# A change to a kernel

A Trainium2 kernel in Tile for eight cores. Each change is traced through the code before it is run; then its result is given, and at the end why.

## The inputs

From the reference program:

~~~python
D_MODEL = 1024
BATCH = 1
SEQ = 256
DEPTH = 1
HEAD_DIM = 64
N_HEADS_NA = 8
N_HEADS_DIL = 8
D_NA = N_HEADS_NA * HEAD_DIM
D_DIL = N_HEADS_DIL * HEAD_DIM
D_MIX = D_NA + D_DIL
GRID_W = 64
NA_ROWS_MAX = 8
NA_COLS = 16
DIL_CONFIGS = ((128, 1), (512, 4), (2048, 16))
Q_BLOCK = 128
PEER_HEADS = 8
PEER_NKEYS = 128
PEER_N = PEER_NKEYS * PEER_NKEYS
PEER_DKEY = 256
PEER_TOPK = 16
PEER_TOKEN_BLOCK = 128
EPS = 1e-6
kernel_name = "hybrid_na_dilated_peer_block"
_drawn_inputs = setup_float32
def setup_float32(seed: int = 0) -> dict:
    key = jax.random.key(0)
    ks = jax.random.split(key, 16)
    f32 = jnp.float32
    L, D = DEPTH, D_MODEL
    def nrm(k, shape, std):
        return jax.random.normal(k, shape, f32) * std
    return {
        "x": nrm(ks[0], (BATCH, SEQ, D), 1.0),
        "c": nrm(ks[1], (BATCH, D), 1.0),
        "ada_w": nrm(ks[2], (L, D, 6 * D), 0.5 * D ** -0.5),
        "ada_b": nrm(ks[3], (L, 6 * D), 0.01),
        "norm1_g": 1.0 + nrm(ks[4], (L, D), 0.02),
        "w_in": nrm(ks[5], (L, D, 3 * D_MIX), D ** -0.5),
        "na_rpb": nrm(ks[6], (L, N_HEADS_NA, 2 * NA_ROWS_MAX - 1, 2 * NA_COLS - 1), 0.1),
        "out_norm_na_g": 1.0 + nrm(ks[7], (L, D_NA), 0.02),
        "out_norm_dil_g": 1.0 + nrm(ks[8], (L, D_DIL), 0.02),
        "w_out": nrm(ks[9], (L, D_MIX, D), D_MIX ** -0.5),
        "norm2_g": 1.0 + nrm(ks[10], (L, D), 0.02),
        "peer_wq": nrm(ks[11], (L, D, PEER_HEADS * PEER_DKEY), D ** -0.5),
        "peer_subkeys": nrm(ks[12], (L, 2, PEER_NKEYS, PEER_DKEY // 2), (PEER_DKEY // 2) ** -0.5),
        "peer_u": nrm(ks[13], (L, PEER_N, D), D ** -0.5),
        "peer_v": nrm(ks[14], (L, PEER_N, D), 1.0),
        "final_g": 1.0 + nrm(ks[15], (D,), 0.02),
    }
def setup_float32(seed=0):
    import zlib
    import numpy as np
    out = dict(_drawn_inputs(seed))
    spreads = {}
    factors = {'norm1_g': 4.169,
     'na_rpb': 2.865,
     'out_norm_na_g': 69.623,
     'out_norm_dil_g': 71.765,
     'final_g': 23.04,
     'norm2_g': 17.964}
    for name, (base, spread) in spreads.items():
        noise = np.random.default_rng([zlib.crc32(name.encode()), seed]).standard_normal(out[name].shape)
        drawn = base * np.exp(spread * noise) if base else spread * noise
        out[name] = __import__('jax').numpy.asarray(drawn.astype(out[name].dtype))
    for name, factor in factors.items():
        out[name] = (out[name] * factor).astype(out[name].dtype)
    return out
def setup_inputs():
    return {k: jnp.asarray(v).astype(jnp.bfloat16) for k, v in setup_float32(0).items()}
~~~

## The kernel

This version passes the check below. Parts that the changes do not touch are left out, as marked.

~~~python
from contextlib import ExitStack
import numpy as np
import ml_dtypes
import concourse.bass as bass
import concourse.tile as tile
from concourse import mybir
F32 = mybir.dt.float32
F16 = mybir.dt.float16
BF16 = mybir.dt.bfloat16
I32 = mybir.dt.int32
U16 = mybir.dt.uint16
AF = mybir.ActivationFunctionType
OP = mybir.AluOpType
AX = mybir.AxisListType
GROUPS = [list(range(8))]
NEG = -1.0e30
EPS = 1e-6
def input_shard_spec():
    eight = ("core_a", "core_b", "hbm")
    return {
        "c": (None, eight),
        "ada_w": (None, eight, None),
        "na_rpb": (None, eight, None, None),
        "peer_wq": (None, None, eight),
    }
def _bias_table():
    bf = ml_dtypes.bfloat16
    pos = np.arange(256)
    dist = np.abs(pos[:, None] - pos[None, :])
    mult = (dist <= 64) * 1.0 + (dist % 4 == 0) + (dist % 16 == 0)
# ... lines 31 to 34 left out
    hi = dil.astype(bf)
    lo = np.where(dil > -1e29, dil - hi.astype(np.float32), 0.0).astype(bf)
# ... lines 37 to 42 left out
def kernel(tc, ins, outs):
# ... lines 44 to 46 left out
    pid = nc.partition_id()
    v, s, g, pe, sy = nc.vector, nc.scalar, nc.gpsimd, nc.tensor, nc.sync
    ET = mybir.EngineType
    def after(inst, dep, why="bulk load behind an exchange"):
        tc.add_manual_dep(inst.ins, dep.ins.name,
                          mybir.DependencyInfo(mybir.DependencyClass.Sync, mybir.DependencyReason.DATA), reason=why)
        return inst
    with ExitStack() as st:
        cst = st.enter_context(tc.sbuf_pool(name="cst", bufs=1))
        big = st.enter_context(tc.sbuf_pool(name="big", bufs=1))
        wk = st.enter_context(tc.sbuf_pool(name="wk", bufs=1))
        rot = st.enter_context(tc.sbuf_pool(name="rot", bufs=2))
        upl = st.enter_context(tc.sbuf_pool(name="upl", bufs=5))
        pst = st.enter_context(tc.psum_pool(name="pst", bufs=2))
        psm = st.enter_context(tc.psum_pool(name="psm", bufs=2))
        psg = st.enter_context(tc.psum_pool(name="psg", bufs=2))
        st.enter_context(tc.manual_schedule(engines={ET.PE, ET.Activation, ET.DVE, ET.SP}))
        def exchange(dst, src, **pat):
            with tc.collective(replica_groups=GROUPS, shared_outs=[dst], sems=1) as cc:
                (recv,) = cc.sems
                inc = cc.remote_dma_broadcast_einops(dst, src, remote_sem=recv, **pat)
                cc.wait_inc(recv, inc, acquire=[dst])
        def exchanges(items):
            with tc.collective(replica_groups=GROUPS, shared_outs=[i[0] for i in items], sems=len(items)) as cc:
                incs = [cc.remote_dma_broadcast_einops(d, x, remote_sem=sem, **pat)
                        for (d, x, pat), sem in zip(items, cc.sems)]
                for (d, x, pat), sem, inc in zip(items, cc.sems, incs):
                    cc.wait_inc(sem, inc, acquire=[d])
        s.preload_act_table_set("natural_log_exp_and_others")
        ct = cst.tile([128, 1], BF16, name="ct")
        sy.dma_start(out=ct[:], in_=ins["c"].rearrange("o p -> p o"))
        xown = cst.tile([32, 1024], BF16, name="xown")
        sy.dma_start(out=xown[:], in_=ins["x"][0, bass.ds(pid * 32, 32), :])
        adaw = big.tile([128, 6144], BF16, name="adaw", tag="adaw")
        adsrc = ins["ada_w"][0]
        sy.dma_start(out=adaw[:, 0:2048], in_=adsrc[:, 0:2048])
        win = big.tile([128, 8, 6, 64], BF16, name="win", tag="r3")
        wsrc = ins["w_in"].rearrange("o (k p) (c n) -> p (o k) c n", p=128, n=512)
        def load_win(a):
            return [sy.dma_start(out=win[:, :, 2 * a + b, :], in_=wsrc[:, :, 3 * b + a, bass.ds(pid * 64, 64)])
                    for b in range(2)]
        load_win(0)
        dif = cst.tile([128, 128], I32, name="dif")
        g.iota(dif[:], pattern=[[1, 128]], base=0, channel_multiplier=-1)
        sumi = cst.tile([128, 128], I32, name="sumi")
        g.iota(sumi[:], pattern=[[1, 128]], base=0, channel_multiplier=1)
        vrow = cst.tile([80, 128], BF16, name="vrow")
        g.dma_start(out=vrow[0:48, :], in_=ins["ada_b"].rearrange("o (k p) -> (o k) p", p=128))
        g.dma_start(out=vrow[48:56, :], in_=ins["norm1_g"].rearrange("o (k p) -> (o k) p", p=128))
        zero = cst.tile([128, 512], BF16, name="zero")
        v.memset(zero[:], 0.0)
        def warm(n):
            wp = psg.tile([128, 512], F32, name="wp", tag="g")
            for _ in range(n):
                pe.matmul(wp[:], lhsT=zero[:, 0:128], rhs=zero[:], start=True, stop=True)
        warm(5)
        identb = cst.tile([128, 128], BF16, name="identb")
        v.tensor_scalar(out=identb[:], in0=dif[:], scalar1=0, scalar2=None, op0=OP.is_equal)
        ident16 = cst.tile([128, 128], F16, name="ident16")
        v.tensor_copy(out=ident16[:], in_=identb[:])
        ones = cst.tile([128, 128], BF16, name="ones")
        v.memset(ones[:], 1.0 / 1024)
        epst = cst.tile([128, 1], F32, name="epst")
        v.memset(epst[:], EPS)
        g.dma_start(out=vrow[56:64, :], in_=ins["norm2_g"].rearrange("o (k p) -> (o k) p", p=128))
        g.dma_start(out=vrow[64:72, :], in_=ins["final_g"].rearrange("(k p) -> k p", p=128))
        g.dma_start(out=vrow[72:80, 0:64], in_=ins["out_norm_na_g"].rearrange("o (k p) -> (o k) p", p=64))
        g.dma_start(out=vrow[72:80, 64:128], in_=ins["out_norm_dil_g"].rearrange("o (k p) -> (o k) p", p=64))
        iota7 = cst.tile([128, 128], I32, name="iota7")
        g.iota(iota7[:], pattern=[[1, 128]], base=0, channel_multiplier=0)
        code = cst.tile([128, 78], I32, name="code")
        g.iota(code[:, 0:32], pattern=[[1, 32]], base=0, channel_multiplier=0)
        g.iota(code[:, 32:42], pattern=[[16, 2], [1, 5]], base=32, channel_multiplier=0)
        g.iota(code[:, 42:78], pattern=[[16, 12], [1, 3]], base=64, channel_multiplier=0)
        iotaA = cst.tile([128, 16, 16], F16, name="iotaA")
        g.iota(iotaA[:], pattern=[[1, 16], [0, 16]], base=0, channel_multiplier=0,
               allow_small_or_imprecise_dtypes=True)
        sg = cst.tile([128, 1], F32, name="sg")
# ... lines 125 to 128 left out
        sc16 = cst.tile([128, 1], F16, name="sc16")
        v.tensor_tensor(out=sc16[:], in0=sg[:], in1=ct[:], op=OP.mult)
        def rpow(dst, ss):
            t = rot.tile(list(ss.shape), F32, name="lnt")
            s.activation(out=t[:], in_=ss, func=AF.Ln, bias=epst[0:ss.shape[0], :])
            s.activation(out=dst, in_=t[:], func=AF.Exp, scale=-0.5)
        def over_t(ap, n=8):
            return ap.unsqueeze(2).broadcast_to([128, n, 32])
        def over_k(ap, n=8):
            return ap.unsqueeze(1).broadcast_to([128, n, 32])
        def colsum(ps, src, weights, ks):
            sq = rot.tile([128, len(ks), 32], BF16, name="sq")
            s.activation(out=sq[:], in_=src, func=AF.Square)
            for i, k in enumerate(ks):
                pe.matmul(ps[:], lhsT=weights[:], rhs=sq[:, i, :], start=(k == 0), stop=(k == 7))
        xoT = pst.tile([128, 8, 32], BF16, name="xoT", tag="t")
        for k in range(8):
            pe.transpose(xoT[:, k, :], xown[:, 128 * k:128 * k + 128], identb[0:32, 0:32])
        xTs = wk.tile([128, 8, 32], F32, name="xTs")
        cs1 = psm.tile([128, 32], F32, name="cs1", tag="m")
        colsum(cs1, xoT[:], ones, range(8))
        v.tensor_copy(out=xTs[:], in_=xoT[:])
        r0 = wk.tile([128, 32], F32, name="r0")
        rpow(r0[:], cs1[:])
        xnT = wk.tile([128, 8, 32], F16, name="xnT")
        v.tensor_tensor(out=xnT[:], in0=xTs[:], in1=over_k(r0[:]), op=OP.mult)
        xall = big.tile([128, 8, 8, 32], F16, name="xall", tag="r1")
        x_exchange = (xall[:].rearrange("p r c t -> p r (c t)"), xnT[:].rearrange("p c t -> p (c t)"),
                      dict(repeat="R p f -> S p R f"))
        v.tensor_scalar(out=sumi[:], in0=sumi[:], scalar1=127, scalar2=None, op0=OP.bitwise_and)
        flip = cst.tile([128, 128], BF16, name="flip")
        v.tensor_scalar(out=flip[:], in0=sumi[:], scalar1=63, scalar2=None, op0=OP.is_equal)
        blk = cst.tile([128, 128], BF16, name="blk")
        v.memset(blk[:], 0.0)
        v.memset(blk[0:64, 0:64], 1.0 / 512)
        v.memset(blk[64:128, 64:128], 1.0 / 512)
        vps = pst.tile([128, 80], BF16, name="vps", tag="t")
        pe.transpose(vps[:], vrow[:], identb[0:80, 0:80])
        vec = cst.tile([128, 80], F32, name="vec")
        def modulate(lo, n):
            ps = psm.tile([128, n], F32, name="mps", tag="m")
            for f in range(n):
                fc = 128 * (lo + f)
                pe.matmul(ps[:, f:f + 1], lhsT=adaw[:, fc:fc + 128], rhs=sc16[:], start=True, stop=True)
            mine = wk.tile([128, n], F32, name="mymod%d" % lo)
            got = v.tensor_copy(out=mine[:], in_=ps[:])
            parts = wk.tile([128, 8, n], F32, name="mod8_%d" % lo)
            return got, parts, (parts[:], mine[:], dict(repeat="R p f -> S p R f"))
        def mod_sum(dst, parts, lo, n):
            v.tensor_reduce(out=dst, in_=parts[:].rearrange("p r f -> p f r"), axis=AX.X, op=OP.add)
            return v.tensor_tensor(out=dst, in0=dst, in1=vec[:, lo:lo + n], op=OP.add)
        got_my, parts1, m_exchange = modulate(0, 16)
        exchanges([x_exchange, m_exchange])
        v.tensor_copy(out=vec[:], in_=vps[:])
        warm(8)
        iotaT = cst.tile([128, 128, 16], F16, name="iotaT")
        g.iota(iotaT[:], pattern=[[1, 128], [0, 16]], base=0, channel_multiplier=0,
               allow_small_or_imprecise_dtypes=True)
        rpb = cst.tile([128, 6, 64], BF16, name="rpb")
        rh = ins["na_rpb"].rearrange("a b c d -> (a b c d)")
        first = load_win(1)
        after(first[0], got_my)
        for half in range(2):
            src = bass.AP(rh.tensor, (5 - half) * 31 - 48, [[1, 64], [31, 6], [1, 64]])
            sy.dma_start(out=rpb[64 * half:64 * half + 64, :, :], in_=src)
        bias = big.tile([128, 1088], U16, name="bias", tag="bias")
        sy.dma_start(out=bias[:], in_=tbias[bass.ds(pid * 128, 128), :])
# ... lines 196 to 199 left out
        subk = cst.tile([128, 2, 128], BF16, name="subk")
        sy.dma_start(out=subk[:], in_=ins["peer_subkeys"].rearrange("o q n d -> n (o q) d"))
        sy.dma_start(out=adaw[:, 2048:5120], in_=adsrc[:, 2048:5120])
        wout = big.tile([128, 8, 1024], BF16, name="wout", tag="wout")
        wo = ins["w_out"].rearrange("o (h k p) n -> h p (o k) n", h=2, p=64)
        def load_wout(j):
            return [sy.dma_start(out=wout[64 * h:64 * h + 64, :, 256 * j:256 * j + 256],
                                 in_=wo[h][:, :, 256 * j:256 * j + 256]) for h in range(2)]
        for j in range(3):
            load_wout(j)
        modA = cst.tile([128, 16], F32, name="modA")
        mod_sum(modA[:], parts1, 0, 16)
        A1 = cst.tile([128, 8], F32, name="A1")
        v.scalar_tensor_tensor(out=A1[:], in0=modA[:, 8:16], scalar=1.0, in1=vec[:, 48:56], op0=OP.add, op1=OP.mult)
        hT = big.tile([128, 8, 256], F16, name="hT", tag="r2")
        for k in range(8):
            o = hT[:, k, :].rearrange("p (r t) -> p r t", t=32)
            if k % 3 != 1:
                v.tensor_scalar(out=o, in0=xall[:, :, k, :], scalar1=A1[:, k:k + 1],
                                scalar2=modA[:, k:k + 1], op0=OP.mult, op1=OP.add)
            else:
                s.activation(out=o, in_=xall[:, :, k, :], func=AF.Identity,
                             scale=A1[:, k:k + 1], bias=modA[:, k:k + 1])
        rpbm = cst.tile([128, 6, 64], BF16, name="rpbm")
        v.tensor_tensor(out=rpbm[:], in0=rpb[:], in1=namask.unsqueeze(1).broadcast_to([128, 6, 64]), op=OP.add)
        sps = [[(psm if h == 0 else psg).tile([128, 256], F32, name="sp%d%d" % (h, b), tag="s" if h == 0 else "g")
                for b in range(2)] for h in range(2)]
        pps = [psm.tile([128, 256], F32, name="pp%d" % j, tag="m") for j in range(2)]
        qk = [wk.tile([128, 256], F16, name="qk%d" % j) for j in range(2)]
        vv = wk.tile([128, 2, 128], F16, name="vv")
        oT = wk.tile([128, 256], F16, name="oT")
        def project(j):
            for k in range(8):
                pe.matmul(pps[j][:], lhsT=win[:, k, 2 * j:2 * j + 2, :].rearrange("p a b -> p (a b)"), rhs=hT[:, k, :],
                          start=(k == 0), stop=(k == 7))
            if j == 0:
                s.activation(out=qk[0][:], in_=pps[0][:], func=AF.Copy, scale=0.125)
            else:
                v.tensor_copy(out=qk[1][:], in_=pps[1][:])
        v_evac = [pst.tile([128, 128], F32, name="ppv", tag="t") for _ in range(2)]
        def project_v(b):
            for k in range(8):
                pe.matmul(v_evac[b][:], lhsT=hT[:, k, 128 * b:128 * b + 128],
                          rhs=win[:, k, 4:6, :].rearrange("p a b -> p (a b)"), start=(k == 0), stop=(k == 7))
# ... lines 244 to 248 left out
        for b in range(2):
            pe.matmul(sps[1][b][:], lhsT=identb[:], rhs=bhi[:, b, :], start=True, stop=False)
            pe.matmul(sps[1][b][:], lhsT=identb[:], rhs=blo[:, b, :], start=False, stop=False)
        for h in range(2):
            for b in range(2):
                pe.matmul(sps[h][b][:], lhsT=qk[0][64 * h:64 * h + 64, 128 * b:128 * b + 128],
                          rhs=qk[1][64 * h:64 * h + 64, :], start=False, stop=True)
        for b in range(2):
            project_v(b)
        _, parts2, m2_exchange = modulate(16, 24)
        ps_, sms = {}, {}
        for h in range(2):
            for b in range(2):
                mx = wk.tile([128, 1], F32, name="mx%d%d" % (h, b))
                v.tensor_reduce(out=mx[:], in_=sps[h][b][:], axis=AX.X, op=OP.max, negate=True)
                p = wk.tile([128, 256], F16, name="p%d%d" % (h, b))
                sm = wk.tile([128, 1], F32, name="sm%d%d" % (h, b))
                s.activation(out=p[:], in_=sps[h][b][:], func=AF.Exp, bias=mx[:], accum_out=sm[:])
                ps_[h, b], sms[h, b] = p, sm
        ops = psm.tile([128, 256], F32, name="ops", tag="m")
        for h in range(2):
            ptp = pst.tile([128, 2, 256], F16, name="ptp", tag="t")
            for b in range(2):
                p, sm = ps_[h, b], sms[h, b]
                v.reciprocal(out=sm[:], in_=sm[:])
                v.tensor_scalar(out=p[:], in0=p[:], scalar1=sm[:], scalar2=None, op0=OP.mult)
                if h == 0:
                    v.tensor_copy(out=vv[:, b, :], in_=v_evac[b][:])
                for kb in range(2):
                    pe.transpose(ptp[:, kb, 128 * b:128 * b + 128], p[:, 128 * kb:128 * kb + 128], ident16[:])
            pT = wk.tile([128, 2, 256], F16, name="pT%d" % h)
            if h == 0:
                s.activation(out=pT[:], in_=ptp[:], func=AF.Copy)
            else:
                v.tensor_copy(out=pT[:, 0, :], in_=ptp[:, 0, :])
                s.activation(out=pT[:, 1, :], in_=ptp[:, 1, :], func=AF.Copy)
            for kb in range(2):
                pe.matmul(ops[64 * h:64 * h + 64, :], lhsT=vv[:, kb, 64 * h:64 * h + 64], rhs=pT[:, kb, :],
                          start=(kb == 0), stop=(kb == 1))
        got_o = v.tensor_copy(out=oT[:], in_=ops[:])
        cat = wk.tile([128, 8, 32], F16, name="cat")
        exchanges([m2_exchange, (cat[:], oT[:], dict(rearrange="R p (S t) -> S p R t"))])
        for d in load_wout(3)[:1]:
            after(d, got_o)
        wq = big.tile([128, 8, 256], BF16, name="wq", tag="wq")
        sy.dma_start(out=wq[:], in_=ins["peer_wq"].rearrange("o (k p) n -> p (o k) n", p=128))
        Uq = [upl.tile([128, 4, 1024], BF16, name="uq") for _ in range(4)]
        us = ins["peer_u"].rearrange("o (a b) d -> a (o b) d", a=128)
        vs = ins["peer_v"].rearrange("o (a b) d -> a (o b) d", a=128)
        bulk = []
        def load_rows(dst, src, il, dep=None):
            d = sy.dma_start(out=dst[:, il % 4, :], in_=src[:, pid * 16 + il, :] if False else src[:, bass.ds(pid * 16 + il, 1), :])
            if dep is not None:
                after(d, dep)
            if len(bulk) >= 3:
                after(d, bulk[-3], "paced bulk load")
            bulk.append(d)
        for il in range(3):
            load_rows(Uq[il // 4], us, il)
        catg = wk.tile([128, 8, 32], F16, name="catg")
        v.tensor_tensor(out=catg[:], in0=cat[:], in1=over_t(vec[:, 72:80]), op=OP.mult)
        cs2 = psg.tile([128, 32], F32, name="cs2", tag="g")
        colsum(cs2, cat[:], blk, range(8))
        modB = cst.tile([128, 24], F32, name="modB")
        mod_sum(modB[:], parts2, 16, 24)
        G1, SH2, SC2 = modB[:, 0:8], modB[:, 8:16], modB[:, 16:24]
        A2 = cst.tile([128, 8], F32, name="A2")
        v.scalar_tensor_tensor(out=A2[:], in0=SC2, scalar=1.0, in1=vec[:, 56:64], op0=OP.add, op1=OP.mult)
        SH2b = cst.tile([128, 8, 32], F16, name="SH2b")
        v.tensor_copy(out=SH2b[:], in_=over_t(SH2))
        r1 = wk.tile([128, 32], F16, name="r1")
        rpow(r1[:], cs2[:])
        catn = wk.tile([128, 8, 32], F16, name="catn")
        v.tensor_tensor(out=catn[:], in0=catg[:], in1=over_k(r1[:]), op=OP.mult)
        xnew = wk.tile([128, 8, 32], F32, name="xnew")
        h2a = wk.tile([128, 8, 32], F16, name="h2a")
        cs3 = psg.tile([128, 32], F32, name="cs3", tag="g")
        yps = [psm.tile([128, 4, 32], F32, name="yps%d" % j, tag="s") for j in range(2)]
# ... lines 327 to 337 left out
        r2 = wk.tile([128, 32], F16, name="r2")
        rpow(r2[:], cs3[:])
        v.tensor_tensor(out=h2a[:], in0=h2a[:], in1=over_k(r2[:]), op=OP.mult)
        h2o = wk.tile([128, 8, 32], F16, name="h2o")
        got_h = v.tensor_tensor(out=h2o[:], in0=h2a[:], in1=SH2b[:], op=OP.add)
        h2T = wk.tile([128, 8, 256], F16, name="h2T")
# ... lines 344 to 346 left out
        for il in range(3, 16):
            load_rows(Uq[il // 4], us, il, got_h if il == 3 else None)
        Vq = []
        def load_v(i):
            t = upl.tile([128, 4, 1024], BF16, name="uq")
            for il in range(4 * i, 4 * i + 4):
                load_rows(t, vs, il)
            Vq.append(t)
        UT = big.tile([128, 16, 8, 128], BF16, name="UT")
        gl = big.tile([128, 16, 256], F16, name="gl")
        done_t = [0]
        def u_transposes(ev, upto):
            while done_t[0] < upto:
                il = done_t[0]
                done_t[0] += 1
                for hf in range(2):
                    ut = pst.tile([128, 4, 128], BF16, name="ut", tag="t")
                    for c in range(4):
                        cc_ = 4 * hf + c
                        pe.transpose(ut[:, c, :], Uq[il // 4][:, il % 4, 128 * cc_:128 * cc_ + 128], identb[:])
                    if ev[hf] == "v":
                        v.tensor_copy(out=UT[:, il, 4 * hf:4 * hf + 4, :], in_=ut[:])
                    else:
                        s.activation(out=UT[:, il, 4 * hf:4 * hf + 4, :], in_=ut[:], func=AF.Copy)
                if il % 4 == 3 and il // 4 < 3:
                    load_v(il // 4 + 1)
        def a_block(il):
            ap_ = psm.tile([128, 256], F32, name="ap", tag="m")
            for c in range(8):
                pe.matmul(ap_[:], lhsT=UT[:, il, c, :], rhs=h2v[:, c], start=(c == 0), stop=(c == 7))
            s.activation(out=gl[:, il, :], in_=ap_[:], func=AF.Gelu)
        load_v(0)
        skT = cst.tile([128, 2, 128], BF16, name="skT")
        skp = pst.tile([128, 2, 128], BF16, name="skp", tag="t")
# ... lines 381 to 384 left out
        qT = wk.tile([128, 2, 256], F16, name="qT")
        for q in range(2):
            pp = psm.tile([128, 256], F32, name="pq", tag="m")
# ... lines 388 to 391 left out
            if q == 0:
                s.activation(out=o, in_=i, func=AF.Copy)
            else:
                v.tensor_copy(out=o, in_=i)
        scp = psm.tile([128, 2, 2, 128], F32, name="scp", tag="s")
        for q in range(2):
            for b in range(2):
                pe.matmul(scp[:, q, b, :], lhsT=qT[:, q, 128 * b:128 * b + 128], rhs=skT[:, q, :], start=True, stop=True)
        def route():
            scs = wk.tile([128, 4, 128], I32, name="scs")
            v.scalar_tensor_tensor(out=scs[:], in0=scp[:].rearrange("p q b n -> p (q b) n").bitcast(I32), scalar=-128,
                                   in1=iota7[:].unsqueeze(1).broadcast_to([128, 4, 128]),
                                   op0=OP.bitwise_and, op1=OP.bitwise_or)
            top = wk.tile([128, 2, 2, 16], F32, name="top")
            topf = top[:].rearrange("p q b a -> p (q b) a")
            x0 = scs[:].bitcast(F32)
            x1 = wk.tile([128, 4, 128], F32, name="x1")
# ... lines 409 to 414 left out
            tix = wk.tile([128, 4, 16], I32, name="tix")
            v.tensor_scalar(out=tix[:], in0=topf.bitcast(I32), scalar1=127, scalar2=None, op0=OP.bitwise_and)
            tixb = wk.tile([128, 4, 16, 16], F16, name="tixb")
            s.activation(out=tixb[:], in_=tix[:].unsqueeze(3).broadcast_to([128, 4, 16, 16]), func=AF.Copy)
            cand = wk.tile([128, 2, 78], F32, name="cand")
            for (o, a0, na, nb) in ((0, 0, 2, 16), (32, 2, 2, 5), (42, 4, 12, 3)):
                v.tensor_tensor(out=cand[:, :, o:o + na * nb].rearrange("p b (x y) -> p b x y", y=nb),
                                in0=top[:, 0, :, a0:a0 + na].unsqueeze(3).broadcast_to([128, 2, na, nb]),
                                in1=top[:, 1, :, 0:nb].unsqueeze(2).broadcast_to([128, 2, na, nb]), op=OP.add)
            ci = cand[:].bitcast(I32)
            v.scalar_tensor_tensor(out=ci, in0=ci, scalar=-256, in1=code[:].unsqueeze(1).broadcast_to([128, 2, 78]),
                                   op0=OP.bitwise_and, op1=OP.bitwise_or)
            best = wk.tile([128, 2, 16], F32, name="best")
            c1 = wk.tile([128, 2, 78], F32, name="c1")
# ... lines 429 to 431 left out
                v.match_replace(out=c1[:, b], in_to_replace=best[:, b, 0:8], in_values=cand[:, b], imm_value=-3.0e38)
            for b in range(2):
                v.max(out=best[:, b, 8:16], in_=c1[:, b])
            ge = wk.tile([128, 2, 16], F32, name="ge")
            v.tensor_tensor(out=ge[:], in0=best[:], in1=best[:, :, 0:1].broadcast_to([128, 2, 16]), op=OP.subtract)
            s.activation(out=ge[:], in_=ge[:], func=AF.Tanh, scale=0.5)
            pa = wk.tile([128, 2, 2, 16], I32, name="pa")
            bi = best[:].bitcast(I32)
            v.tensor_scalar(out=pa[:, 0], in0=bi, scalar1=4, scalar2=15, op0=OP.logical_shift_right,
                            op1=OP.bitwise_and)
            v.tensor_scalar(out=pa[:, 1], in0=bi, scalar1=15, scalar2=None, op0=OP.bitwise_and)
            paf = wk.tile([128, 4, 16], F16, name="paf")
            v.tensor_copy(out=paf[:], in_=pa[:].rearrange("p q b j -> p (q b) j"))
            gd = wk.tile([128, 2, 16], F32, name="gd")
            v.tensor_scalar(out=gd[:], in0=ge[:], scalar1=-1.0, scalar2=1.0, op0=OP.mult, op1=OP.add)
            eq = wk.tile([128, 4, 16, 16], F16, name="eq")
            v.tensor_tensor(out=eq[:], in0=paf[:].unsqueeze(2).broadcast_to([128, 4, 16, 16]),
                            in1=iotaA[:].unsqueeze(1).broadcast_to([128, 4, 16, 16]), op=OP.is_equal)
            v.reciprocal(out=gd[:], in_=gd[:])
            v.tensor_tensor(out=eq[:], in0=eq[:], in1=tixb[:], op=OP.mult)
            v.scalar_tensor_tensor(out=ge[:], in0=ge[:], scalar=1.0, in1=gd[:], op0=OP.add, op1=OP.mult)
            v.tensor_tensor(out=eq[:, :, 0:8], in0=eq[:, :, 0:8], in1=eq[:, :, 8:16], op=OP.add)
            gz = wk.tile([128, 2], F32, name="gz")
            v.tensor_reduce(out=gz[:], in_=ge[:], axis=AX.X, op=OP.add)
# ... lines 456 to 458 left out
            pk = wk.tile([128, 2, 3, 16], F16, name="pk")
# ... lines 460 to 464 left out
        def send_route(pk):
            pkp = pst.tile([48, 256], F16, name="pkp", tag="t")
            for b in range(2):
                pe.transpose(pkp[:, 128 * b:128 * b + 128], pk[:, b].rearrange("p a b -> p (a b)"), ident16[:])
            pks = wk.tile([48, 8, 2, 16], F16, name="pks")
            v.tensor_copy(out=pks[:], in_=pkp[:].rearrange("p (b s t) -> p s b t", b=2, s=8))
            rt = wk.tile([128, 3, 32], F16, name="rt")
            exchange(rt[:], pks[:].rearrange("p s b t -> p (s b t)"),
                     rearrange="R (k j) (S t) -> S (R j) k t", sizes=dict(k=3))
            return [rt[:, :, 16 * b:16 * b + 16] for b in range(2)]
        ohs = big.tile([128, 2, 2, 128, 16], F16, name="ohs", tag="wout")
        def one_hots(b, rt):
            idx = [rt[:, k, :].unsqueeze(1).broadcast_to([128, 128, 16]) for k in range(3)]
            v.tensor_tensor(out=ohs[:, b, 0], in0=idx[0], in1=iotaT[:], op=OP.is_equal)
            lo = rot.tile([128, 16], F16, name="lo")
            loi = rot.tile([128, 16], I32, name="loi")
            v.tensor_copy(out=loi[:], in_=rt[:, 1, :])
            v.tensor_scalar(out=loi[:], in0=loi[:], scalar1=15, scalar2=None, op0=OP.bitwise_and)
            v.tensor_copy(out=lo[:], in_=loi[:])
            hi = rot.tile([128, 16], F16, name="hi")
            v.tensor_tensor(out=hi[:], in0=rt[:, 1, :], in1=lo[:], op=OP.subtract)
            eh = rot.tile([128, 8, 16], F16, name="eh")
            v.tensor_tensor(out=eh[:], in0=hi[:].unsqueeze(1).broadcast_to([128, 8, 16]),
                            in1=iotaT[:, 0:128:16, :], op=OP.is_equal)
            v.tensor_tensor(out=eh[:], in0=eh[:], in1=rt[:, 2, :].unsqueeze(1).broadcast_to([128, 8, 16]), op=OP.mult)
            el = rot.tile([128, 16, 16], F16, name="el")
            v.tensor_tensor(out=el[:], in0=lo[:].unsqueeze(1).broadcast_to([128, 16, 16]), in1=iotaA[:], op=OP.is_equal)
            v.tensor_tensor(out=ohs[:, b, 1].rearrange("p (h l) t -> p h l t", l=16),
                            in0=eh[:].unsqueeze(2).broadcast_to([128, 8, 16, 16]),
                            in1=el[:].unsqueeze(1).broadcast_to([128, 8, 16, 16]), op=OP.mult)
        def gate_matrix(b, ev):
            gs = big.tile([128, 128, 16], F16, name="gs%d" % b, tag="r%d" % b)
            for tq in range(4):
                gp = psg.tile([128, 4, 128], F32, name="gp", tag="g")
                for tl in range(4):
                    t = 4 * tq + tl
                    pe.matmul(gp[:, tl, :], lhsT=ohs[:, b, 0, :, t], rhs=ohs[:, b, 1, :, t], start=True, stop=True)
                o, i = gs[:, :, 4 * tq:4 * tq + 4], gp[:].rearrange("p t x -> p x t")
                if ev[tq] == "v":
                    v.tensor_copy(out=o, in_=i)
                else:
                    s.activation(out=o, in_=i, func=AF.Copy)
            gr = big.tile([128, 8, 16, 16], F16, name="gr%d" % b, tag="r%d" % (2 + b))
            exchange(gr[:].rearrange("p r i t -> p r (i t)"), gs[:].rearrange("p x t -> p (x t)"),
                     rearrange="R p (S f) -> S p R f")
            return gr
        W = big.tile([128, 16, 256], F16, name="W")
        Wv = W[:].rearrange("p i (r h t) -> p i r h t", h=2, t=16)
        glv = gl[:].rearrange("p i (r h t) -> p i r h t", h=2, t=16)
        def weigh(iq, b, gr):
            sl = slice(4 * iq, 4 * iq + 4)
            v.tensor_tensor(out=Wv[:, sl, :, b, :], in0=gr[:, :, sl, :].rearrange("p r i t -> p i r t"),
                            in1=glv[:, sl, :, b, :], op=OP.mult)
        pk = route()
        for il in range(5):
            a_block(il)
            u_transposes("ss", il + 4)
        rts = send_route(pk)
        one_hots(0, rts[0])
        a_block(5)
        u_transposes("ss", 9)
        a_block(6)
        u_transposes("ss", 10)
        a_block(7)
        one_hots(1, rts[1])
        gr0 = gate_matrix(0, "ssss")
        u_transposes("ss", 11)
        a_block(8)
        u_transposes("ss", 12)
        a_block(9)
        gr1 = gate_matrix(1, "svsv")
        u_transposes("sv", 13)
        for iq in range(2):
            weigh(iq, 0, gr0)
# ... lines 539 to 554 left out
        sy.dma_start(out=adaw[:, 5120:6144], in_=adsrc[:, 5120:6144])
        _, parts3, m3_exchange = modulate(40, 8)
        exchanges([m3_exchange])
        G2 = cst.tile([128, 8], F32, name="G2")
        xf = wk.tile([128, 8, 32], F32, name="xf")
        xg = wk.tile([128, 8, 32], BF16, name="xg")
        cs4 = psg.tile([32, 1], F32, name="cs4", tag="g")
        fp = pst.tile([32, 1024], BF16, name="fp", tag="t")
        pieces = ((0, 4), (4, 6), (6, 8))
        reds = []
        def finish(ph):
# ... lines 566 to 570 left out
            sq = rot.tile([128, n, 32], BF16, name="sqf")
# ... lines 572 to 577 left out
        for ph, (c0, c1) in enumerate(pieces):
            n = c1 - c0
            ypart = wk.tile([128, 8, n, 32], BF16, name="ypart%d" % ph)
            for c in range(c0, c1):
                yp = psm.tile([128, 256], F32, name="yp", tag="m")
# ... lines 583 to 592 left out
            yred = wk.tile([128, 32 * n], BF16, name="yred%d" % ph)
# ... lines 594 to 603 left out
        r3 = wk.tile([32, 1], F32, name="r3")
        rpow(r3[:], cs4[:])
        halves = []
        for hf in range(2):
            sl = slice(512 * hf, 512 * hf + 512)
            fo = wk.tile([32, 512], BF16, name="fo%d" % hf)
# ... lines 610 to 613 left out
            fall = big.tile([32, 8, 512], BF16, name="fall%d" % hf, tag=("adaw", "wout")[hf])
            halves.append((fall[:], fo[:], dict(repeat="R p f -> S p R f")))
        exchanges(halves)
        for hf in range(2):
# ... lines 618 to 620 left out
~~~

## The check

Each version is built for the chip and then run in the instruction-level simulator with its race detector on. The run must end, and the outputs must be finite and agree with the reference within bounds. A version can fail by a data race, a semaphore race, a deadlock, NaN or inf, wrong values, a read of memory that it has not written, or a refusal by the build. The simulator fills memory that was never written with NaN and refuses most reads of bytes that still belong to an earlier tile. Tile gives a tile its slot at its first write; tiles of one tag take their slots in the order in which the code first writes them, while other ready work may be reordered; a deadlock over slots is found when the kernel is built. The race detector takes semaphore waits and drains, with what follows from them, as order. Queue order serves between TensorE's matmuls and transposes, except in the row-tile case below; on another engine it does not order a compute instruction's write after an earlier compute instruction's read, whatever the distance. It also counts as data races, when nothing orders them, two engines on one PSUM bank and 32-partition quadrant, reads included; two matmuls from different row tiles of one tiling mode into one bank and quadrant; and two Pool instructions in which different Q7 cores both read or both write the same 16 partitions, the cores being counted from each operand's start partition. A wait on an engine's compute instruction covers its earlier compute instructions. Most reads of SBUF or PSUM bytes last written under another tensor's name are refused, padding included.

## Change 1, to the kernel above

~~~diff
--- before.py
+++ after.py
@@ -18,6 +18,7 @@
 def input_shard_spec():
     eight = ("core_a", "core_b", "hbm")
     return {
+        "x": (None, eight, None),
         "c": (None, eight),
         "ada_w": (None, eight, None),
         "na_rpb": (None, eight, None, None),
@@ -72,11 +73,14 @@
                         for (d, x, pat), sem in zip(items, cc.sems)]
                 for (d, x, pat), sem, inc in zip(items, cc.sems, incs):
                     cc.wait_inc(sem, inc, acquire=[d])
-        s.preload_act_table_set("natural_log_exp_and_others")
         ct = cst.tile([128, 1], BF16, name="ct")
         sy.dma_start(out=ct[:], in_=ins["c"].rearrange("o p -> p o"))
+        vrow = cst.tile([56, 128], BF16, name="vrow")
+        s.dma_start(out=vrow[0:48, :], in_=ins["ada_b"].rearrange("o (k p) -> (o k) p", p=128))
+        s.dma_start(out=vrow[48:56, :], in_=ins["norm1_g"].rearrange("o (k p) -> (o k) p", p=128))
+        s.preload_act_table_set("natural_log_exp_and_others")
         xown = cst.tile([32, 1024], BF16, name="xown")
-        sy.dma_start(out=xown[:], in_=ins["x"][0, bass.ds(pid * 32, 32), :])
+        sy.dma_start(out=xown[:], in_=ins["x"][0])
         adaw = big.tile([128, 6144], BF16, name="adaw", tag="adaw")
         adsrc = ins["ada_w"][0]
         sy.dma_start(out=adaw[:, 0:2048], in_=adsrc[:, 0:2048])
@@ -90,16 +94,13 @@
         g.iota(dif[:], pattern=[[1, 128]], base=0, channel_multiplier=-1)
         sumi = cst.tile([128, 128], I32, name="sumi")
         g.iota(sumi[:], pattern=[[1, 128]], base=0, channel_multiplier=1)
-        vrow = cst.tile([80, 128], BF16, name="vrow")
-        g.dma_start(out=vrow[0:48, :], in_=ins["ada_b"].rearrange("o (k p) -> (o k) p", p=128))
-        g.dma_start(out=vrow[48:56, :], in_=ins["norm1_g"].rearrange("o (k p) -> (o k) p", p=128))
         zero = cst.tile([128, 512], BF16, name="zero")
         v.memset(zero[:], 0.0)
         def warm(n):
             wp = psg.tile([128, 512], F32, name="wp", tag="g")
             for _ in range(n):
                 pe.matmul(wp[:], lhsT=zero[:, 0:128], rhs=zero[:], start=True, stop=True)
-        warm(5)
+        warm(4)
         identb = cst.tile([128, 128], BF16, name="identb")
         v.tensor_scalar(out=identb[:], in0=dif[:], scalar1=0, scalar2=None, op0=OP.is_equal)
         ident16 = cst.tile([128, 128], F16, name="ident16")
@@ -108,10 +109,11 @@
         v.memset(ones[:], 1.0 / 1024)
         epst = cst.tile([128, 1], F32, name="epst")
         v.memset(epst[:], EPS)
-        g.dma_start(out=vrow[56:64, :], in_=ins["norm2_g"].rearrange("o (k p) -> (o k) p", p=128))
-        g.dma_start(out=vrow[64:72, :], in_=ins["final_g"].rearrange("(k p) -> k p", p=128))
-        g.dma_start(out=vrow[72:80, 0:64], in_=ins["out_norm_na_g"].rearrange("o (k p) -> (o k) p", p=64))
-        g.dma_start(out=vrow[72:80, 64:128], in_=ins["out_norm_dil_g"].rearrange("o (k p) -> (o k) p", p=64))
+        vrowB = cst.tile([24, 128], BF16, name="vrowB")
+        g.dma_start(out=vrowB[0:8, :], in_=ins["norm2_g"].rearrange("o (k p) -> (o k) p", p=128))
+        g.dma_start(out=vrowB[8:16, :], in_=ins["final_g"].rearrange("(k p) -> k p", p=128))
+        g.dma_start(out=vrowB[16:24, 0:64], in_=ins["out_norm_na_g"].rearrange("o (k p) -> (o k) p", p=64))
+        g.dma_start(out=vrowB[16:24, 64:128], in_=ins["out_norm_dil_g"].rearrange("o (k p) -> (o k) p", p=64))
         iota7 = cst.tile([128, 128], I32, name="iota7")
         g.iota(iota7[:], pattern=[[1, 128]], base=0, channel_multiplier=0)
         code = cst.tile([128, 78], I32, name="code")
@@ -162,16 +164,13 @@
         v.memset(blk[:], 0.0)
         v.memset(blk[0:64, 0:64], 1.0 / 512)
         v.memset(blk[64:128, 64:128], 1.0 / 512)
-        vps = pst.tile([128, 80], BF16, name="vps", tag="t")
-        pe.transpose(vps[:], vrow[:], identb[0:80, 0:80])
-        vec = cst.tile([128, 80], F32, name="vec")
-        def modulate(lo, n):
+        def modulate(lo, n, act=False):
             ps = psm.tile([128, n], F32, name="mps", tag="m")
             for f in range(n):
                 fc = 128 * (lo + f)
                 pe.matmul(ps[:, f:f + 1], lhsT=adaw[:, fc:fc + 128], rhs=sc16[:], start=True, stop=True)
             mine = wk.tile([128, n], F32, name="mymod%d" % lo)
-            got = v.tensor_copy(out=mine[:], in_=ps[:])
+            got = s.activation(out=mine[:], in_=ps[:], func=AF.Copy) if act else v.tensor_copy(out=mine[:], in_=ps[:])
             parts = wk.tile([128, 8, n], F32, name="mod8_%d" % lo)
             return got, parts, (parts[:], mine[:], dict(repeat="R p f -> S p R f"))
         def mod_sum(dst, parts, lo, n):
@@ -179,11 +178,11 @@
             return v.tensor_tensor(out=dst, in0=dst, in1=vec[:, lo:lo + n], op=OP.add)
         got_my, parts1, m_exchange = modulate(0, 16)
         exchanges([x_exchange, m_exchange])
-        v.tensor_copy(out=vec[:], in_=vps[:])
-        warm(8)
-        iotaT = cst.tile([128, 128, 16], F16, name="iotaT")
-        g.iota(iotaT[:], pattern=[[1, 128], [0, 16]], base=0, channel_multiplier=0,
-               allow_small_or_imprecise_dtypes=True)
+        vec = cst.tile([128, 80], F32, name="vec")
+        vps = psm.tile([128, 80], BF16, name="vps", tag="s")
+        pe.transpose(vps[:, 0:56], vrow[:], identb[0:56, 0:56])
+        v.tensor_copy(out=vec[:, 0:56], in_=vps[:, 0:56])
+        warm(4)
         rpb = cst.tile([128, 6, 64], BF16, name="rpb")
         rh = ins["na_rpb"].rearrange("a b c d -> (a b c d)")
         first = load_win(1)
@@ -214,12 +213,18 @@
         hT = big.tile([128, 8, 256], F16, name="hT", tag="r2")
         for k in range(8):
             o = hT[:, k, :].rearrange("p (r t) -> p r t", t=32)
-            if k % 3 != 1:
-                v.tensor_scalar(out=o, in0=xall[:, :, k, :], scalar1=A1[:, k:k + 1],
-                                scalar2=modA[:, k:k + 1], op0=OP.mult, op1=OP.add)
+            if k in (0, 1, 3, 4, 6, 7):
+                hT_inst = (g if k == 7 else v).tensor_scalar(out=o, in0=xall[:, :, k, :], scalar1=A1[:, k:k + 1],
+                                                   scalar2=modA[:, k:k + 1], op0=OP.mult, op1=OP.add)
             else:
                 s.activation(out=o, in_=xall[:, :, k, :], func=AF.Identity,
                              scale=A1[:, k:k + 1], bias=modA[:, k:k + 1])
+        iotaT = cst.tile([128, 128, 16], F16, name="iotaT")
+        iota_inst = g.iota(iotaT[:], pattern=[[1, 128], [0, 16]], base=0, channel_multiplier=0,
+               allow_small_or_imprecise_dtypes=True)
+        tc.add_manual_dep(iota_inst.ins, hT_inst.ins.name,
+                          mybir.DependencyInfo(mybir.DependencyClass.NoSync, mybir.DependencyReason.DATA),
+                          reason="not ahead of the exchanges")
         rpbm = cst.tile([128, 6, 64], BF16, name="rpbm")
         v.tensor_tensor(out=rpbm[:], in0=rpb[:], in1=namask.unsqueeze(1).broadcast_to([128, 6, 64]), op=OP.add)
         sps = [[(psm if h == 0 else psg).tile([128, 256], F32, name="sp%d%d" % (h, b), tag="s" if h == 0 else "g")
@@ -255,7 +260,6 @@
                           rhs=qk[1][64 * h:64 * h + 64, :], start=False, stop=True)
         for b in range(2):
             project_v(b)
-        _, parts2, m2_exchange = modulate(16, 24)
         ps_, sms = {}, {}
         for h in range(2):
             for b in range(2):
@@ -265,27 +269,31 @@
                 sm = wk.tile([128, 1], F32, name="sm%d%d" % (h, b))
                 s.activation(out=p[:], in_=sps[h][b][:], func=AF.Exp, bias=mx[:], accum_out=sm[:])
                 ps_[h, b], sms[h, b] = p, sm
-        ops = psm.tile([128, 256], F32, name="ops", tag="m")
+        for b in range(2):
+            v.tensor_copy(out=vv[:, b, :], in_=v_evac[b][:])
+        ptps = []
         for h in range(2):
             ptp = pst.tile([128, 2, 256], F16, name="ptp", tag="t")
+            ptps.append(ptp)
             for b in range(2):
                 p, sm = ps_[h, b], sms[h, b]
                 v.reciprocal(out=sm[:], in_=sm[:])
                 v.tensor_scalar(out=p[:], in0=p[:], scalar1=sm[:], scalar2=None, op0=OP.mult)
-                if h == 0:
-                    v.tensor_copy(out=vv[:, b, :], in_=v_evac[b][:])
                 for kb in range(2):
                     pe.transpose(ptp[:, kb, 128 * b:128 * b + 128], p[:, 128 * kb:128 * kb + 128], ident16[:])
-            pT = wk.tile([128, 2, 256], F16, name="pT%d" % h)
-            if h == 0:
-                s.activation(out=pT[:], in_=ptp[:], func=AF.Copy)
-            else:
-                v.tensor_copy(out=pT[:, 0, :], in_=ptp[:, 0, :])
-                s.activation(out=pT[:, 1, :], in_=ptp[:, 1, :], func=AF.Copy)
+        pTs = [wk.tile([128, 2, 256], F16, name="pT%d" % h) for h in range(2)]
+        s.activation(out=pTs[0][:], in_=ptps[0][:], func=AF.Copy)
+        v.tensor_copy(out=pTs[1][:, 0, :], in_=ptps[1][:, 0, :])
+        s.activation(out=pTs[1][:, 1, :], in_=ptps[1][:, 1, :], func=AF.Copy)
+        ops = psm.tile([128, 256], F32, name="ops", tag="s")
+        _, parts2, m2_exchange = modulate(16, 24, True)
+        pe.transpose(vps[:, 56:80], vrowB[:], identb[0:24, 0:24])
+        for h in range(2):
             for kb in range(2):
-                pe.matmul(ops[64 * h:64 * h + 64, :], lhsT=vv[:, kb, 64 * h:64 * h + 64], rhs=pT[:, kb, :],
+                pe.matmul(ops[64 * h:64 * h + 64, :], lhsT=vv[:, kb, 64 * h:64 * h + 64], rhs=pTs[h][:, kb, :],
                           start=(kb == 0), stop=(kb == 1))
         got_o = v.tensor_copy(out=oT[:], in_=ops[:])
+        v.tensor_copy(out=vec[:, 56:80], in_=vps[:, 56:80])
         cat = wk.tile([128, 8, 32], F16, name="cat")
         exchanges([m2_exchange, (cat[:], oT[:], dict(rearrange="R p (S t) -> S p R t"))])
         for d in load_wout(3)[:1]:
@@ -397,6 +405,7 @@
         for q in range(2):
             for b in range(2):
                 pe.matmul(scp[:, q, b, :], lhsT=qT[:, q, 128 * b:128 * b + 128], rhs=skT[:, q, :], start=True, stop=True)
+        ge = wk.tile([128, 2, 16], F32, name="ge")
         def route():
             scs = wk.tile([128, 4, 128], I32, name="scs")
             v.scalar_tensor_tensor(out=scs[:], in0=scp[:].rearrange("p q b n -> p (q b) n").bitcast(I32), scalar=-128,
@@ -415,7 +424,7 @@
             tix = wk.tile([128, 4, 16], I32, name="tix")
             v.tensor_scalar(out=tix[:], in0=topf.bitcast(I32), scalar1=127, scalar2=None, op0=OP.bitwise_and)
             tixb = wk.tile([128, 4, 16, 16], F16, name="tixb")
-            s.activation(out=tixb[:], in_=tix[:].unsqueeze(3).broadcast_to([128, 4, 16, 16]), func=AF.Copy)
+            g.tensor_copy(out=tixb[:], in_=tix[:].unsqueeze(3).broadcast_to([128, 4, 16, 16]))
             cand = wk.tile([128, 2, 78], F32, name="cand")
             for (o, a0, na, nb) in ((0, 0, 2, 16), (32, 2, 2, 5), (42, 4, 12, 3)):
                 v.tensor_tensor(out=cand[:, :, o:o + na * nb].rearrange("p b (x y) -> p b x y", y=nb),
@@ -432,9 +441,7 @@
                 v.match_replace(out=c1[:, b], in_to_replace=best[:, b, 0:8], in_values=cand[:, b], imm_value=-3.0e38)
             for b in range(2):
                 v.max(out=best[:, b, 8:16], in_=c1[:, b])
-            ge = wk.tile([128, 2, 16], F32, name="ge")
             v.tensor_tensor(out=ge[:], in0=best[:], in1=best[:, :, 0:1].broadcast_to([128, 2, 16]), op=OP.subtract)
-            s.activation(out=ge[:], in_=ge[:], func=AF.Tanh, scale=0.5)
             pa = wk.tile([128, 2, 2, 16], I32, name="pa")
             bi = best[:].bitcast(I32)
             v.tensor_scalar(out=pa[:, 0], in0=bi, scalar1=4, scalar2=15, op0=OP.logical_shift_right,
@@ -443,6 +450,8 @@
             paf = wk.tile([128, 4, 16], F16, name="paf")
             v.tensor_copy(out=paf[:], in_=pa[:].rearrange("p q b j -> p (q b) j"))
             gd = wk.tile([128, 2, 16], F32, name="gd")
+            return paf, gd, tixb
+        def route2(paf, gd, tixb):
             v.tensor_scalar(out=gd[:], in0=ge[:], scalar1=-1.0, scalar2=1.0, op0=OP.mult, op1=OP.add)
             eq = wk.tile([128, 4, 16, 16], F16, name="eq")
             v.tensor_tensor(out=eq[:], in0=paf[:].unsqueeze(2).broadcast_to([128, 4, 16, 16]),
@@ -471,27 +480,32 @@
             rt = wk.tile([128, 3, 32], F16, name="rt")
             exchange(rt[:], pks[:].rearrange("p s b t -> p (s b t)"),
                      rearrange="R (k j) (S t) -> S (R j) k t", sizes=dict(k=3))
-            return [rt[:, :, 16 * b:16 * b + 16] for b in range(2)]
+            return rt
         ohs = big.tile([128, 2, 2, 128, 16], F16, name="ohs", tag="wout")
+        eh = wk.tile([128, 8, 32], F16, name="eh")
+        el = wk.tile([128, 16, 32], F16, name="el")
         def one_hots(b, rt):
-            idx = [rt[:, k, :].unsqueeze(1).broadcast_to([128, 128, 16]) for k in range(3)]
-            v.tensor_tensor(out=ohs[:, b, 0], in0=idx[0], in1=iotaT[:], op=OP.is_equal)
-            lo = rot.tile([128, 16], F16, name="lo")
-            loi = rot.tile([128, 16], I32, name="loi")
-            v.tensor_copy(out=loi[:], in_=rt[:, 1, :])
-            v.tensor_scalar(out=loi[:], in0=loi[:], scalar1=15, scalar2=None, op0=OP.bitwise_and)
-            v.tensor_copy(out=lo[:], in_=loi[:])
-            hi = rot.tile([128, 16], F16, name="hi")
-            v.tensor_tensor(out=hi[:], in0=rt[:, 1, :], in1=lo[:], op=OP.subtract)
-            eh = rot.tile([128, 8, 16], F16, name="eh")
-            v.tensor_tensor(out=eh[:], in0=hi[:].unsqueeze(1).broadcast_to([128, 8, 16]),
-                            in1=iotaT[:, 0:128:16, :], op=OP.is_equal)
-            v.tensor_tensor(out=eh[:], in0=eh[:], in1=rt[:, 2, :].unsqueeze(1).broadcast_to([128, 8, 16]), op=OP.mult)
-            el = rot.tile([128, 16, 16], F16, name="el")
-            v.tensor_tensor(out=el[:], in0=lo[:].unsqueeze(1).broadcast_to([128, 16, 16]), in1=iotaA[:], op=OP.is_equal)
+            v.tensor_tensor(out=ohs[:, b, 0], in0=rt[:, 0, 16 * b:16 * b + 16].unsqueeze(1).broadcast_to([128, 128, 16]),
+                            in1=iotaT[:], op=OP.is_equal)
+            if b == 0:
+                loi = wk.tile([128, 32], I32, name="loi")
+                v.tensor_copy(out=loi[:], in_=rt[:, 1, :])
+                v.tensor_scalar(out=loi[:], in0=loi[:], scalar1=15, scalar2=None, op0=OP.bitwise_and)
+                lo = wk.tile([128, 32], F16, name="lo")
+                v.tensor_copy(out=lo[:], in_=loi[:])
+                hi = wk.tile([128, 32], F16, name="hi")
+                v.tensor_tensor(out=hi[:], in0=rt[:, 1, :], in1=lo[:], op=OP.subtract)
+                for hf in range(2):
+                    sl = slice(16 * hf, 16 * hf + 16)
+                    v.tensor_tensor(out=el[:, :, sl], in0=lo[:, sl].unsqueeze(1).broadcast_to([128, 16, 16]),
+                                    in1=iotaA[:], op=OP.is_equal)
+                    v.tensor_tensor(out=eh[:, :, sl], in0=hi[:, sl].unsqueeze(1).broadcast_to([128, 8, 16]),
+                                    in1=iotaT[:, 0:128:16, :], op=OP.is_equal)
+                v.tensor_tensor(out=eh[:], in0=eh[:], in1=rt[:, 2, :].unsqueeze(1).broadcast_to([128, 8, 32]), op=OP.mult)
+            sl = slice(16 * b, 16 * b + 16)
             v.tensor_tensor(out=ohs[:, b, 1].rearrange("p (h l) t -> p h l t", l=16),
-                            in0=eh[:].unsqueeze(2).broadcast_to([128, 8, 16, 16]),
-                            in1=el[:].unsqueeze(1).broadcast_to([128, 8, 16, 16]), op=OP.mult)
+                            in0=eh[:, :, sl].unsqueeze(2).broadcast_to([128, 8, 16, 16]),
+                            in1=el[:, :, sl].unsqueeze(1).broadcast_to([128, 8, 16, 16]), op=OP.mult)
         def gate_matrix(b, ev):
             gs = big.tile([128, 128, 16], F16, name="gs%d" % b, tag="r%d" % b)
             for tq in range(4):
@@ -515,18 +529,22 @@
             sl = slice(4 * iq, 4 * iq + 4)
             v.tensor_tensor(out=Wv[:, sl, :, b, :], in0=gr[:, :, sl, :].rearrange("p r i t -> p i r t"),
                             in1=glv[:, sl, :, b, :], op=OP.mult)
-        pk = route()
-        for il in range(5):
+        parts_r = route()
+        for il in range(4):
             a_block(il)
             u_transposes("ss", il + 4)
+        s.activation(out=ge[:], in_=ge[:], func=AF.Tanh, scale=0.5)
+        pk = route2(*parts_r)
+        a_block(4)
+        u_transposes("ss", 8)
         rts = send_route(pk)
-        one_hots(0, rts[0])
         a_block(5)
         u_transposes("ss", 9)
+        one_hots(0, rts)
         a_block(6)
         u_transposes("ss", 10)
         a_block(7)
-        one_hots(1, rts[1])
+        one_hots(1, rts)
         gr0 = gate_matrix(0, "ssss")
         u_transposes("ss", 11)
         a_block(8)
~~~

### Trace

1. The diff in order.
 - Spec: `x` is sharded on axis 1, and `xown` loads `ins["x"][0]`.
 - `vrow` shrinks to 56 rows and is loaded from the ACT queue. The table preload moves after it.
 - `warm(5)` becomes `warm(4)`.
 - New `vrowB` [24,128] gets four Pool DMAs.
 - `vps` leaves pst tag "t"; `modulate` gains `act`.
 - `vps` is now in psm tag "s", with columns 0:56 transposed and copied early; `warm(8)` becomes `warm(4)`, and `iotaT` leaves this place.
 - hT: k = 2, 5 on ACT, k = 7 on Pool, the rest on DVE. `iotaT` follows with a NoSync edge.
 - Attention: `modulate(16, 24)` moves later, both `vv` copies move ahead, `pTs` is a list, `ops` is in tag "s", and `vps[:, 56:80]` is written and read there.
 - Routing: `ge` is hoisted, `tixb` moves to Pool, `route` splits, and Tanh goes behind `a_block(3)`.
 - `one_hots`: `eh` and `el` become full width (32) in wk, and `rt` is returned whole.
 - Main loop: four blocks, then Tanh, `route2`, `a_block(4)`.

2. Does the sharded `x` give the right shape? The length is 256 over 8 cores, so `ins["x"]` is [1, 32, 1024] per core and `ins["x"][0]` is [32, 1024], equal to `xown`. The eight-way tuple is the one that `c` uses, so core r holds rows 32r to 32r+31, the rows that `bass.ds(pid * 32, 32)` took.

3. `vrow` and `vrowB`: rows 0:48 and 48:56 fill all 56. In `vrowB`, rows 0:8, 8:16 and 16:24 are filled, the last by column halves 0:64 and 64:128. Transposing [24,128] with `identb[0:24, 0:24]` gives [128,24], the width of `vps[:, 56:80]`. The columns in `vec` are unchanged: norm2 56:64, final 64:72, out norms 72:80. Every byte has a writer before its transpose.

4. PSUM slots. The tags are pst "t", psm "m", psm "s" and psg "g", each with `bufs=2`, and each tile is padded to a bank: 8 banks, all of PSUM. Tag "s" has exactly two slots. In code order its tiles are now `vps`, `sps[0][0]`, `sps[0][1]`, `ops`, `yps0`, `yps1`, `scp`.

5. How long does `vps` live? Its first write is `pe.transpose(vps[:, 0:56], ...)`, before hT is formed. Its last write is `pe.transpose(vps[:, 56:80], vrowB[:], ...)`, after `modulate(16, 24, True)`. Its last read is `v.tensor_copy(out=vec[:, 56:80], in_=vps[:, 56:80])`, after `got_o`. A tile's release depends on all its accessors, so the slot stays taken until that copy. The early `vec[:, 0:56]` copy releases nothing.

6. When do `sps[0][0]` and `sps[0][1]` need slots? Lines 244 to 248 are left out. The printed loop over h and b issues `pe.matmul(sps[h][b][:], ..., start=False, stop=True)`. For h = 0 these accumulate onto something, as for h = 1, where `start=True` is printed. If a write to both tiles stands in the omitted lines, both are first written before either receives its last matmul. Three tiles are then live in two slots: `vps`, `sps[0][0]`, `sps[0][1]`.

7. Could `sps[0][1]` get the slot of `sps[0][0]` instead, should its first write be the printed matmul (h=0, b=1)? That slot is released by the `mx00` reduction and the Exp for (0,0). In that case the queues would not block there: the (0,0) matmul is complete, and DVE and ACT could read it. But such a matmul would have `start=False` on a fresh tile, with no bias loaded into it, which does not fit a passing version whose h = 1 tiles get `bhi` and `blo` with `start=True`. The printed accumulation requires an earlier seed, so step 6 holds.

8. The cycle, with real instructions. PE reaches the first write of `sps[0][1]`. It needs a "s" slot. Slot 0 holds `vps`, whose release needs the transpose into columns 56:80, later on PE. Slot 1 holds `sps[0][0]`, whose release needs its `stop=True` matmul in the h/b loop, also later on PE. Could PE run the later transpose first? `st.enter_context(tc.manual_schedule(engines={ET.PE, ...}))` keeps PE in written order. Even if it could be hoisted, the read of `vps[:, 56:80]` stands on DVE behind `got_o`, which needs `ops`, which needs the softmax of `sps[0][1]`; DVE is in the manual set too. The wait is circular.

9. Tag "t": `v_evac` takes both slots, and the `vv` copies now precede both `ptp` tiles, so both get slots; the `pTs` copies read them afterwards. `skp` and others follow after release. Tag "m": `pps0` and `pps1` are evacuated to `qk` before `mps` is written. No further cycle there.

10. hT on Pool: `xall`, `A1`, `modA` and `hT` are all SBUF, legal for Pool. At k = 7 `hT_inst` is the Pool instruction, so the edge to `iota_inst` runs within one engine. `iotaT` is first read in `one_hots`, far later. `tixb` from `tix` is SBUF to SBUF, int32 to fp16 with values below 128, exact.

11. `ge`: written by the subtract in `route()`, Tanh in place after `a_block(3)`, then read in `route2`. The values are the same. Part of both functions is left out; the printed `ge` lines keep their order.

12. `one_hots`: with b = 0, `el` and `eh` are filled for columns 0:16 and 16:32 and `eh` is multiplied once at width 32. b = 1 reads `sl` 16:32, already written. `eh` is 8×32×2 = 512 bytes and `el` 1024; the removed rotating pairs held 2×256 and 2×512, so space does not grow through them.

13. Weighing. The only finding is slot tag "s": `vps` is held across the two `sps[0]` tiles in two slots. It does not depend on timing, because PE and DVE order is fixed as written. The unseen lines matter only for where the seeds of `sps[0]` stand, and `start=False` in the printed loop places them before it. Everything else closes. The forecast is that the build finds the slot deadlock.

Verdict before the run: it deadlocks (chance of passing: 4 in 100).

### Result

The version deadlocked.

~~~text
concourse.bass_interp.DeadlockException: Deadlock detected!
Tile sp01_289 (needed by I-319, InstMatmult from kernel.py::252) is waiting for a slot of tag 's' of pool 'psm' (bufs=2); all of that tag's slots are held by sp00_288, vps_243.
If the tiles on a line above must be live at the same time, raise bufs= for their tag or give some of them another tag.
Core 0, ins I-320, InstMatmult from kernel.py::255 deadlocked waiting for instruction I-319, InstMatmult from kernel.py::252 to start in instruction I-320
Core 0, ins I-321, InstMatmult from kernel.py::256 deadlocked waiting for instruction I-320, InstMatmult from kernel.py::255 to start in instruction I-321
Core 0, ins I-322, InstMatmult from kernel.py::255 deadlocked waiting for instruction I-321, InstMatmult from kernel.py::256 to start in instruction I-322
Core 0, ins I-322, InstMatmult from kernel.py::255 deadlocked waiting for instruction I-320, InstMatmult from kernel.py::255 to start in instruction I-322
Core 0, ins I-323, InstMatmult from kernel.py::256 deadlocked waiting for instruction I-320, InstMatmult from kernel.py::255 to start in instruction I-323
Core 0, ins I-324, InstMatmult from kernel.py::259 deadlocked waiting for instruction I-323, InstMatmult from kernel.py::256 to start in instruction I-324
Core 0, ins I-325, InstMatmult from kernel.py::259 deadlocked waiting for instruction I-319, InstMatmult from kernel.py::252 to start in instruction I-325
Core 0, ins I-325, InstMatmult from kernel.py::259 deadlocked waiting for instruction I-324, InstMatmult from kernel.py::259 to start in instruction I-325
Core 0, ins I-326, InstMatmult from kernel.py::259 deadlocked waiting for instruction I-321, InstMatmult from kernels/tile_own_9
~~~

## Trying a fix

Step 8 found it: the message's first line has `sp01_289` (needed by I-319) waiting while `sp00_288` and `vps_243` hold both slots of tag "s". The two `vps` halves need separate tiles, so the early `vec` copy frees the first; the message's tail is cut.

~~~diff
--- before.py
+++ after.py
@@ -180,5 +180,5 @@
         exchanges([x_exchange, m_exchange])
         vec = cst.tile([128, 80], F32, name="vec")
-        vps = psm.tile([128, 80], BF16, name="vps", tag="s")
+        vps = psm.tile([128, 56], BF16, name="vps", tag="s")
         pe.transpose(vps[:, 0:56], vrow[:], identb[0:56, 0:56])
         v.tensor_copy(out=vec[:, 0:56], in_=vps[:, 0:56])
@@ -288,5 +288,6 @@
         ops = psm.tile([128, 256], F32, name="ops", tag="s")
         _, parts2, m2_exchange = modulate(16, 24, True)
-        pe.transpose(vps[:, 56:80], vrowB[:], identb[0:24, 0:24])
+        vpsB = psm.tile([128, 24], BF16, name="vpsB", tag="s")
+        pe.transpose(vpsB[:], vrowB[:], identb[0:24, 0:24])
         for h in range(2):
             for kb in range(2):
@@ -294,5 +295,5 @@
                           start=(kb == 0), stop=(kb == 1))
         got_o = v.tensor_copy(out=oT[:], in_=ops[:])
-        v.tensor_copy(out=vec[:, 56:80], in_=vps[:, 56:80])
+        v.tensor_copy(out=vec[:, 56:80], in_=vpsB[:])
         cat = wk.tile([128, 8, 32], F16, name="cat")
         exchanges([m2_exchange, (cat[:], oT[:], dict(rearrange="R p (S t) -> S p R t"))])
~~~

The early copy is now the last use of `vps`, so both `sps[0]` tiles find slots. `vpsB` and `ops` are first written after the `sps[0]` readers in program order, and both are read before `yps0` and `yps1`. Tag "s" still has two banks, and `vec` keeps its columns. The remaining risk is a fault that the deadlock hid, in the Pool work on hT and `tixb` or in the left-out lines; success looks likely. Chance of passing: 85 in 100.

The patched version passed the check.

The run confirms that splitting `vps` at its two copies cures the deadlock and that nothing behind it fails the check; the patched version was not run on a chip. Every part of the change stays, with `vpsB` still in tag "s". `yps0` and `yps1` now find their slots through the reads of `vpsB` and `ops`.

## Why change 1 failed

The message shows the first half of the rule: a tile cannot be first written while all slots of its tag are held. The second half is how Tile releases a slot: only after every access of the tile that holds it.

Before the change, `vps` had one transpose and one copy, both ahead of hT, and stood in `pst` tag "t". Tag "s" of `psm` was left to the two `sps[0]` tiles while the scores were formed.

On a chip. The build stops while the instructions are being ordered, so no program exists and nothing reaches a chip.

The trace in hindsight. The forecast of the trace was right. Steps 4 to 6 and 8 decided it and hold. Steps 6 and 7 rested on left-out lines: the seeds of `sps[0]` were inferred from `start=False` in the printed loop. The message settles that, since it puts the first need of `sp01` at ::252, ahead of the `sps[1]` seeds at ::255 and ::256. The trace named no second fault, and the run of the patched version shows none. The parts that steps 2, 3 and 9 to 12 closed stand in it, apart from the `vps` and `vpsB` lines.

To carry over. When a change moves a tile to another tag or gives it a later last access, list the tiles of that tag first written before that access. If at one of these first writes all `bufs` slots are held by tiles whose last accesses can only come after that write, by a fixed queue order or by data, the build deadlocks.
